# A change to a kernel

A Trainium2 kernel in raw Bass. Each change is traced through the code before it is run; then its result is given, and at the end why.

## The inputs

From the reference program:

~~~python
D_MODEL = 1024
BATCH = 1
SEQ = 1024
DEPTH = 2
DEC_BATCH = 1
DEC_SEQ = 32
PAST_LEN = 2048
CHUNK = 64
HEAD_DIM = 64
A_HEADS = 6
A_KV_HEADS = 2
A_GROUP = A_HEADS // A_KV_HEADS
WINDOW = 128
A_PAST_CHUNKS = WINDOW // CHUNK
B_HEADS = 5
B_PAST_CHUNKS = 8
B_REACH = B_PAST_CHUNKS * CHUNK
B_MAX_REL = 256
B_REL_SIZE = B_MAX_REL + CHUNK
C_HEADS = 5
C_QBLOCK = 128
FORGET_BIAS = 3.0
T5_BUCKETS = 32
T5_MAX_DIST = 128
D_FF = 4 * D_MODEL
ALPHA = (2 * DEPTH) ** 0.25
BETA = (8 * DEPTH) ** -0.25
LN_EPS = 1e-5
RMS_EPS = 1e-6
A_Q_W = A_HEADS * HEAD_DIM
A_KV_W = A_KV_HEADS * HEAD_DIM
B_W = B_HEADS * HEAD_DIM
C_W = C_HEADS * HEAD_DIM
IN_SIZES = (A_Q_W, A_KV_W, A_KV_W, B_W, B_W, B_W, C_W, C_W, C_W, C_HEADS)
IN_W = sum(IN_SIZES)
IN_SPLITS = tuple(sum(IN_SIZES[: i + 1]) for i in range(len(IN_SIZES) - 1))
kernel_name = "hybrid_streaming_encoder_step"
_drawn_inputs = setup_inputs
def setup_inputs(seed: int = 0) -> dict:
    key = jax.random.key(seed)
    ks = jax.random.split(key, 32)
    f32 = jnp.float32
    def nrm(k, shape, s=1.0):
        return s * jax.random.normal(k, shape, f32)
    la = min(WINDOW, PAST_LEN)
    lb = min(B_REACH, PAST_LEN)
    return {
        "x_prompt": nrm(ks[0], (BATCH, SEQ, D_MODEL)),
        "x_sample": nrm(ks[1], (DEC_BATCH, DEC_SEQ, D_MODEL)),
        "cache_a_k": nrm(ks[2], (DEPTH, DEC_BATCH, la, A_KV_HEADS, HEAD_DIM)),
        "cache_a_v": nrm(ks[3], (DEPTH, DEC_BATCH, la, A_KV_HEADS, HEAD_DIM)),
        "cache_b_k": nrm(ks[4], (DEPTH, DEC_BATCH, lb, B_HEADS, HEAD_DIM)),
        "cache_b_v": nrm(ks[5], (DEPTH, DEC_BATCH, lb, B_HEADS, HEAD_DIM)),
        "cache_c_k": nrm(ks[6], (DEPTH, DEC_BATCH, PAST_LEN, C_HEADS, HEAD_DIM)),
        "cache_c_v": nrm(ks[7], (DEPTH, DEC_BATCH, PAST_LEN, C_HEADS, HEAD_DIM)),
        "cache_c_lf": jax.nn.log_sigmoid(nrm(ks[8], (DEPTH, DEC_BATCH, PAST_LEN, C_HEADS)) + FORGET_BIAS),
        "c_prompt": nrm(ks[9], (BATCH, D_MODEL)),
        "c_sample": nrm(ks[10], (DEC_BATCH, D_MODEL)),
        "w_ada": nrm(ks[11], (DEPTH, D_MODEL, 6 * D_MODEL), D_MODEL ** -0.5),
        "b_ada": nrm(ks[12], (DEPTH, 6 * D_MODEL), 0.02),
        "w_in": nrm(ks[13], (DEPTH, D_MODEL, IN_W), D_MODEL ** -0.5),
        "a_sink": nrm(ks[14], (DEPTH, A_HEADS), 0.5),
        "t5_table": nrm(ks[15], (T5_BUCKETS, A_HEADS), 0.5),
        "b_rel": nrm(ks[16], (DEPTH, B_HEADS, B_REL_SIZE), 0.5),
        "b_f": FORGET_BIAS + nrm(ks[17], (DEPTH, C_HEADS), 0.5),
        "g_out": 1.0 + nrm(ks[18], (DEPTH, D_MODEL), 0.05),
        "w_out": nrm(ks[19], (DEPTH, D_MODEL, D_MODEL), BETA * D_MODEL ** -0.5),
        "ln1_g": 1.0 + nrm(ks[20], (DEPTH, D_MODEL), 0.05),
        "ln1_b": nrm(ks[21], (DEPTH, D_MODEL), 0.02),
        "w1": nrm(ks[22], (DEPTH, D_MODEL, D_FF), D_MODEL ** -0.5),
        "w2": nrm(ks[23], (DEPTH, D_FF, D_MODEL), BETA * D_FF ** -0.5),
        "ln2_g": 1.0 + nrm(ks[24], (DEPTH, D_MODEL), 0.05),
        "ln2_b": nrm(ks[25], (DEPTH, D_MODEL), 0.02),
    }
def setup_inputs(seed=0):
    import zlib
    import numpy as np
    out = dict(_drawn_inputs(seed))
    spreads = {}
    factors = {'cache_c_lf': 4.447, 'a_sink': 8.0, 'g_out': 3.925}
    for name, (base, spread) in spreads.items():
        noise = np.random.default_rng([zlib.crc32(name.encode()), seed]).standard_normal(out[name].shape)
        drawn = base * np.exp(spread * noise) if base else spread * noise
        out[name] = jnp.asarray(drawn.astype(out[name].dtype))
    for name, factor in factors.items():
        out[name] = (out[name] * factor).astype(out[name].dtype)
    return out
~~~

## The kernel

This version passes the check below. Parts that the changes do not touch are left out, as marked.

~~~python
import math
from contextlib import ExitStack
import numpy as np
import concourse.bass as bass
from concourse import mybir
F32 = mybir.dt.float32
F32R = mybir.dt.float32r
ALU = mybir.AluOpType
ACT = mybir.ActivationFunctionType
AX_X = mybir.AxisListType.X
P = 128
D = 1024
KT = D // P
DEPTH = 2
SEQ, DEC = 1024, 32
PAST = 2048
T = SEQ + DEC
NPT = SEQ // P
NTT = NPT + 1
NB = 352
HD = 64
AH, AKV, BH, CH = 6, 2, 5, 5
# ... lines 23 to 26 left out
MASKED = -1.0e30
ADA_CH, IN_CH, OUT_CH = 24, 11, 4
# ... lines 29 to 35 left out
EXT_A, EXT_B = 2 * P + 127, 5 * P + 127
def rows_of(t):
    return P if t < NPT else DEC
def build(nc, io):
    scr_o = nc.dram_tensor("scr_o", [T, D], F32, kind="Internal").ap()
    scr_a = nc.dram_tensor("scr_bias_a", [AH, P * EXT_A], F32, kind="Internal").ap()
    scr_b = nc.dram_tensor("scr_bias_b", [BH, P * EXT_B], F32, kind="Internal").ap()
    scr_fp = nc.dram_tensor("scr_forget_prompt", [CH, SEQ], F32, kind="Internal").ap()
    scr_fs = nc.dram_tensor("scr_forget_sample", [CH, PAST + DEC], F32, kind="Internal").ap()
# ... lines 45 to 48 left out
    def at(name, off, shape, dt=F32):
        assert sbase + off + size(shape) <= limit, (name, sbase + off + size(shape), limit)
        return nc.alloc_sbuf_tensor_at(name, shape, dt, offset=sbase + off)
    with ExitStack() as ctx:
        def sem(name):
            return ctx.enter_context(nc.semaphore(name))
        pos = [0]
        def keep(name, shape, dt=F32):
            off = pos[0]
            pos[0] += (size(shape) + 31) // 32 * 32
            return at(name, off, shape, dt)
        ident = keep("ident", [P, P])
        causal = keep("causal", [P, P])
        one = keep("one", [CH, 1])
        c_silu = keep("c_silu", [P, KT, 2])
        join = keep("join", [4, 2])
        c_tmp = keep("c_tmp", [P, KT, 2])
        mods = keep("mods", [P, 48, 2])
        b_ada = keep("b_ada", [P, 48])
        g_out = keep("g_out", [P, KT])
        sink = keep("sink", [P, AH])
        b_f = keep("b_f", [CH, 1])
        q_smp = keep("q_sample", [P, Q_TILES, DEC])
        k_smp = keep("k_sample", [P, K_TILES, DEC])
        stats = keep("stats", [P, 2, 2, 6])
        mv = keep("mean_var", [P, 2, 2])
# ... lines 75 to 84 stand in the diff
        w_lo = [at(f"w_lo{s}", W0 + 32768 + s * 8192, [P, CW], F32R) for s in range(2)]
        U0 = W0 + 49152
        Q0 = U0 + 67584
# ... lines 88 to 113 left out
        extb = at("ext_b_row", W0 + 16384, [BH, EXT_B])
        G0 = W0 + 20480
        g_e, g_u, g_l, g_c = (at(f"gate_{n}", G0 + 4224 * i, [CH, T]) for i, n in enumerate("eulc"))
        c_lf = at("cache_lf", G0 + 16896, [CH, PAST])
        exta = at("ext_a_row", W0 + 20480, [AH, EXT_A])
        onehot = at("t5_onehot", W0 + 24576, [32, EXT_A])
        t5tab = at("t5_table_s", W0 + 28672, [32, AH])
        V0 = Q0 + 14 * T * 4
        ks_hi = [at(f"keys_hi{s}", W0 + 16384 + 4096 * s, [P, SEQ], F32R) for s in range(2)]
        ks_lo = [at(f"keys_lo{s}", W0 + 24576 + 4096 * s, [P, SEQ], F32R) for s in range(2)]
        pt_hi = [at(f"probs_hi{s}", W0 + 32768 + 4096 * s, [P, 8, P], F32R) for s in range(2)]
        pt_lo = [at(f"probs_lo{s}", W0 + 40960 + 4096 * s, [P, 8, P], F32R) for s in range(2)]
        lg = [at(f"logits{s}", A0 + 4096 * s, [P, D]) for s in range(3)]
# ... lines 127 to 132 stand in the diff
        vc_c = at("vc_c", A0, [P, 16, 320])
        kc_b = at("kc_b", A0 + 20480, [P, 4, 320])
        vc_b = at("vc_b", A0 + 25600, [P, 4, 320])
# ... lines 136 to 144 left out
        psum = ctx.enter_context(nc.psum_tensor("psum", [P, 8, 512], F32))
        lin = [psum[:, 0:3, 0:NB], psum[:, 3:6, 0:NB]]
        wide = [psum[:, 2 * i:2 * i + 2, :].rearrange("p a b -> p (a b)") for i in range(4)]
        tr2 = [w.rearrange("p (b c) -> p b c", c=P) for w in wide]
        all_sems = []
        def S(name):
            s = sem(name)
            all_sems.append(s)
            return s
        def load_tables(act):
            nc.scalar.preload_act_table_set("natural_log_exp_and_others")
        class Own:
            def __init__(self, eng, own):
                self.eng, self.own, self.count, self.last = eng, own, {}, None
            def did(self, ins, s=None):
                s = self.own if s is None else s
                ins.then_inc(s, 1)
                self.count[id(s)] = self.count.get(id(s), 0) + 1
                self.last = (s, self.count[id(s)])
            def settle(self):
                self.eng.wait_ge(*self.last)
        pro_ld, pro_step, pro_act, pro_mm, pro_bias = (
            sem("pro_loaded"), sem("pro_steps"), sem("pro_exp"), sem("pro_matmul"), sem("pro_bias_stored"))
        with nc.Block() as block:
            @block.sync
            def _(sp):
# ... lines 171 to 180 left out
                sp.wait_ge(pro_bias, 16 * (AH + 2))
            @block.gpsimd
            def _(pool):
                pool.memset(ident[:], 0.0).then_inc(pro_step, 1)
                pool.memset(causal[:], 0.0).then_inc(pro_step, 1)
# ... lines 186 to 192 left out
            def _(pe):
                pe.wait_ge(pro_ld, 48)
                pe.matmul(psum[0:AH, 0, 0:EXT_A], t5tab[:], onehot[:], start=True, stop=True).then_inc(pro_mm, 1)
            @block.scalar
            def _(act):
                act.wait_ge(pro_ld, 48)
                act.activation(c_silu[:], c_tmp[:], ACT.Exp, scale=-1.0).then_inc(pro_act, 1)
            @block.vector
            def _(dve):
                dve.wait_ge(pro_mm, 1)
                dve.wait_ge(pro_step, 5)
                dve.tensor_copy(exta[:], psum[0:AH, 0, 0:EXT_A]).then_inc(pro_step, 1)
                dve.wait_ge(pro_act, 1)
                dve.tensor_scalar(c_silu[:], c_silu[:], 1.0, None, ALU.add).then_inc(pro_act, 1)
                dve.wait_ge(pro_act, 2)
                dve.reciprocal(c_silu[:], c_silu[:]).then_inc(pro_act, 1)
                dve.wait_ge(pro_act, 3)
                dve.tensor_tensor(c_silu[:], c_silu[:], c_tmp[:], ALU.mult).then_inc(pro_act, 1)
                dve.tensor_tensor(join[:], ident[0:4, 0:2], ident[0:4, 2:4], ALU.add).then_inc(pro_act, 1)
# ... lines 212 to 229 left out
        def sp_weights(sp, l, first, count):
            def load(n, s):
                sp.wait_ge(raw_free, n + 1)
                sp.dma_start(raw[s][:], io["w_all"][l * CHUNKS + (n + IN0)]).then_inc(raw_in[s], 16)
            pairs(sp, first, count, load)
# ... lines 235 to 247 left out
        def three_pass(pe, out, s, cols, a_hi, a_lo):
            n = len(cols)
            for k, c in enumerate(cols):
                for w, a in ((w_hi, a_hi), (w_hi, a_lo), (w_lo, a_hi)):
                    for b in range(3):
                        mm = pe.matmul(out[:, b, :], w[s][:, c:c + P], a[:, k, b * NB:(b + 1) * NB],
# ... lines 254 to 263 left out
        def first_rsqrt(act, s, r, w, count, var_ready, log_done, root_ready):
# ... lines 265 to 267 left out
            act.activation(rs[0:r, s, 2, 0:w], rs[0:r, s, 1, 0:w], ACT.Exp, scale=-0.5).then_inc(root_ready, 1)
# ... lines 269 to 293 left out
        def scale_shift(act, dst, t, r, scale, shift, done):
            c = 0 if t < NPT else 1
            for k in range(KT):
                i = act.activation(dst[:, k, 0:r], dst[:, k, 0:r], ACT.Identity,
                                   bias=mods[:, shift + k, c:c + 1], scale=mods[:, scale + k, c:c + 1])
            i.then_inc(done, 1)
        def turn(pe, dst, src, r, done):
            for k in range(KT):
                mm = pe.transpose(dst[:, k, 0:r], src[0:r, k * P:(k + 1) * P], ident[0:r, 0:r])
            mm.then_inc(done, 1)
# ... lines 304 to 316 left out
        d_kb, d_qb, d_pool, d_mask, d_sc, d_lg, d_nm, d_ex, d_es = (
            S("d_keys_built"), S("d_queries_built"), S("d_pool"), S("d_masked"), S("d_scores"), S("d_logits"),
            S("d_negmax"), S("d_probs"), S("d_sink"))
# ... lines 320 to 326 stand in the diff
                                                 S("e_head_out"), S("e_dve"))
        e_st = S("e_stored")
# ... lines 329 to 349 left out
        heads = []
# ... lines 351 to 372 left out
        with nc.Fori(0, DEPTH) as l:
            with nc.Block() as block:
                @block.sync
                def _(sp):
# ... lines 377 to 383 left out
                    sp.dma_start(sink[:], io["a_sink"][bass.ds(l, 1), :].broadcast_to([P, AH])).then_inc(par_in, 16)
# ... lines 385 to 408 left out
                def _(pe):
                    pe.sem_inc(ada_used, 2)
                    pe.wait_ge(ada_c, 4)
                    with pe.Fori(0, ADA_CH // ADA_SLOTS) as j:
                        for s in range(ADA_SLOTS):
                            pe.wait_ge(ada_lo, ADA_SLOTS * j + (s + 1 + ADA_SLOTS))
                            for k in range(KT):
                                for w in (w_hi, w_lo):
                                    mm = pe.matmul(psum[:, 4 + s % 2, 0:256], c_st[:, k, :],
                                                   w[s % 2][:, k * 256:(k + 1) * 256],
                                                   start=(k == 0 and w is w_hi), stop=(k == KT - 1 and w is w_lo))
                            mm.then_inc(ada_used, 1)
                    def turn_vectors(first, last):
                        for m in range(first, last):
                            c0 = 512 + m * P
                            mm = pe.matmul(psum[:, 6 + (first > 0), 2 * m:2 * m + 2], ada_v[:, c0:c0 + P], join[:],
                                           start=True, stop=True)
                        mm.then_inc(ada_turned, 1)
# ... lines 427 to 436 left out
                def _(act):
# ... lines 438 to 448 left out
                    with act.Fori(0, ADA_CH // ADA_SLOTS) as j:
                        for s in range(ADA_SLOTS):
                            act.wait_ge(ada_in[s], 16 * j + 16)
                            act.wait_ge(ada_used, ADA_SLOTS * j + (s + 1))
                            act.activation(ada_v[:, bass.ds(256 * ADA_SLOTS * j + 256 * s, 256)],
                                           psum[0:4, 4 + s % 2, 0:256], ACT.Copy).then_inc(ada_sum, 1)
                            act.activation(w_hi[s % 2][:], ada_w[s][:], ACT.Copy).then_inc(ada_hi, 1)
# ... lines 456 to 504 left out
            with nc.Block() as block:
# ... lines 506 to 522 left out
                def _(act):
# ... lines 524 to 538 left out
                    act.activation(g_x[:].rearrange("p (b c) -> p b c", c=NB), lin[0][0:CH], ACT.Identity,
                                   bias=b_f[:]).then_inc(b_ev, 1)
            with nc.Block() as block:
                stored = {("k", 0): 0, ("k", 1): 0, ("v", 0): 0, ("v", 1): 0}
                @block.sync
                def _(sp):
# ... lines 545 to 559 left out
                    for t in range(NTT):
                        r, s = rows_of(t), t % 2
                        for kv, ready, src in (("k", c_kev, k_st[s][0:r, :]), ("v", c_vst, v_st[s][0:r, :])):
# ... lines 563 to 568 left out
                            for g, c0, row in parts:
# ... lines 570 to 573 left out
                                dst = io[name][l, 0, row:row + r].rearrange("t h d -> t (h d)")
# ... lines 575 to 582 left out
                    sp.wait_ge(c_scr, 16 * (BH + 4))
# ... lines 584 to 590 left out
                def _(pe):
                    for t in range(NTT):
                        r, s = rows_of(t), t % 2
                        for dst, base, free, done in ((wide[s], Q_TILES, c_kev, c_ktr),
# ... lines 595 to 597 left out
                            for i in range(K_TILES):
                                mm = pe.transpose(dst[0:r, i * P:(i + 1) * P], qkv[:, base + i, t * P:t * P + r], ident[:])
                            mm.then_inc(done, 1)
                @block.scalar
                def _(act):
                    load_tables(act)
                    act.activation(q_smp[:], qkv[:, 0:Q_TILES, SEQ:T], ACT.Copy).then_inc(c_smp, 1)
                    act.activation(k_smp[:], qkv[:, Q_TILES:Q_TILES + K_TILES, SEQ:T], ACT.Copy).then_inc(c_smp, 1)
                    act.wait_ge(c_gdve, 1)
                    act.activation(g_e[:], g_u[:], ACT.Exp, scale=-1.0).then_inc(c_gact, 1)
                    act.wait_ge(c_gdve, 2)
                    act.activation(g_l[:], g_u[:], ACT.Ln).then_inc(c_gact, 1)
                    for t in range(NTT):
                        r, s = rows_of(t), t % 2
                        act.wait_ge(c_vtr, t + 1)
                        act.activation(v_hl[0:r, t, :, 0, :], wide[2 + s][0:r, 0:KVW].rearrange("p (h d) -> p h d", d=HD),
                                       ACT.Copy).then_inc(c_vhi, 1)
# ... lines 615 to 617 left out
                        act.activation(v_st[s][0:r, :], wide[2 + s][0:r, 0:KVW], ACT.Copy).then_inc(c_vst, 1)
                    act.activation(v_smp[:], wide[2 + NPT % 2][0:DEC, 0:KVW], ACT.Copy).then_inc(c_smp, 1)
                @block.vector
                def _(dve):
# ... lines 622 to 651 left out
                    dve.tensor_copy(extb[:, 0:383], extb[:, 383:384].broadcast_to([BH, 383])).then_inc(c_ext, 1)
                    dve.tensor_copy(extb[:, 703:EXT_B], extb[:, 702:703].broadcast_to([BH, EXT_B - 703])).then_inc(c_ext, 1)
                    for t in range(NTT):
# ... lines 655 to 658 left out
                        dve.tensor_copy(k_st[s][0:r, :], wide[s][0:r, 0:KVW]).then_inc(c_kev, 1)
# ... lines 660 to 662 left out
            NH = len(heads)
# ... lines 664 to 668 left out
            items = [(hn, i) for hn in range(NH) for i in reversed(range(NPT))]
            def blocks(n):
                hn, i = items[n]
                nb = min(i + 1, span[heads[hn][0]])
# ... lines 673 to 677 left out
            with nc.Block() as block:
                @block.sync
                def _(sp):
                    def bias(hn):
                        g, h = heads[hn][0:2]
                        if hn >= 2:
                            sp.wait_ge(d_lg, NPT * (hn - 1))
                        if g == "a":
                            dst, src = bias_h[hn % 2][:, 0:2 * P], bass.AP(scr_a.tensor, h * P * EXT_A + 127,
                                                                           [[EXT_A - 1, P], [1, 2 * P]])
                        elif g == "b":
                            dst, src = bias_h[hn % 2][:, 0:5 * P], bass.AP(scr_b.tensor, h * P * EXT_B + 127,
                                                                           [[EXT_B - 1, P], [1, 5 * P]])
                        else:
                            dst, src = bias_h[hn % 2][:], scr_fp[h:h + 1, :].broadcast_to([P, SEQ])
                        sp.dma_start(dst, src).then_inc(d_bias[hn % 2], 16)
                    def double(hn):
# ... lines 695 to 698 left out
                        a = 64 * heads[hn][3]
                        for k in (ks_hi, ks_lo):
                            sp.dma_start(k[m % 2][64 - a:128 - a, :].bitcast(F32), k[m % 2][a:a + 64, :].bitcast(F32)).then_inc(d_kd[m % 2], 16)
                    bias(0)
                    bias(1)
                    double(0)
                    for hn in range(NH):
                        if hn + 1 < NH:
                            double(hn + 1)
# ... lines 708 to 714 stand in the diff
                        sp.wait_ge(d_ost[s], 16 * NH // 2)
# ... lines 716 to 721 stand in the diff
                            if m >= 2:
                                pool.wait_ge(d_sc, NPT * (last_of[m - 2] + 1))
                            k = qkv[a:a + 64, Q_TILES + kt, 0:SEQ]
                            hi = ks_hi[m % 2][a:a + 64, :]
                            own.did(pool.tensor_copy(hi, k))
                            own.settle()
                            own.did(pool.tensor_tensor(ks_lo[m % 2][a:a + 64, :], k, hi.bitcast(F32), ALU.subtract), d_kb)
                        if hn >= 2:
                            pool.wait_ge(d_sc, NPT * (hn - 1))
                        q = qkv[a:a + 64, qt, 0:SEQ]
                        hi = q_st[s][a:a + 64, :]
                        own.did(pool.tensor_copy(hi, q))
                        own.settle()
                        own.did(pool.tensor_tensor(q_st[s][64 - a:128 - a, :], q, hi.bitcast(F32), ALU.subtract), d_qb)
# ... lines 736 to 743 stand in the diff
                        hn, i = items[n]
                        b0, nb = blocks(n)
                        m = key_head[hn]
                        if i == NPT - 1:
# ... lines 748 to 751 left out
                        for c in range(0, nb, 4):
                            w = min(4, nb - c) * P
                            k0 = (b0 + c) * P
# ... lines 755 to 760 stand in the diff
                        pe.wait_ge(d_ex, n + 1)
                        for c in range(0, nb, 4):
# ... lines 763 to 765 left out
                            for b in range(c, min(c + 4, nb)):
                                mm = pe.transpose(psum[:, 4 + g % 2, (b - c) * P:(b - c + 1) * P],
                                                  lg[n % 3][:, b * P:(b + 1) * P], ident[:])
                            mm.then_inc(d_tr, 1)
                    def attend(n):
                        hn, i = items[n]
                        vc = heads[hn][5]
                        b0, nb = blocks(n)
                        pe.wait_ge(d_lo, turns[n + 1])
                        if n >= 2:
                            pe.wait_ge(d_out, n - 1)
                        for b in range(nb):
                            v = v_hl[:, b0 + b, vc // HD].rearrange("p a b -> p (a b)")
                            for p in (pt_hi, pt_lo):
# ... lines 780 to 785 stand in the diff
                            turn_probs(k - 2)
                        if k + 1 < LAST:
# ... lines 788 to 791 left out
                def _(act):
                    load_tables(act)
# ... lines 794 to 807 stand in the diff
                            act.wait_ge(d_pv, n - 1)
                        for c in range(0, nb, 4):
                            g, w = turns[n] + c // 4, min(4, nb - c)
                            act.wait_ge(d_tr, g + 1)
                            act.activation(pt_hi[n % 2][:, c:c + w, :],
                                           psum[:, 4 + g % 2, 0:w * P].rearrange("p (b c) -> p b c", c=P),
                                           ACT.Copy).then_inc(d_hi, 1)
# ... lines 815 to 817 left out
                        if k < LAST:
                            probs(k)
# ... lines 820 to 825 stand in the diff
                        b0, nb = blocks(n)
                        w, s = nb * P, hn % 2
                        if i == NPT - 1:
                            dve.wait_ge(d_bias[s], 16 * (hn // 2 + 1))
# ... lines 830 to 839 stand in the diff
                        if n >= 3:
                            dve.wait_ge(d_tr, turns[n - 2])
                        own.did(dve.tensor_tensor_reduce(lg[n % 3][:, 0:w], wide[n % 2][:, 0:w], bias, 1.0, -3.0e38,
# ... lines 843 to 850 stand in the diff
                            g, w = turns[n] + c // 4, min(4, nb - c)
                            dve.wait_ge(d_hi, g + 1)
                            own.did(dve.tensor_tensor(pt_lo[n % 2][:, c:c + w, :],
                                                      psum[:, 4 + g % 2, 0:w * P].rearrange("p (b c) -> p b c", c=P),
# ... lines 855 to 875 stand in the diff
                        if 2 <= k < LAST + 2:
                            split_probs(k - 2)
# ... lines 878 to 886 left out
            for hd in heads:
                first_chunk.append(first_chunk[-1] + len(chunks(hd)) + 1)
            with nc.Block() as block:
                @block.sync
                def _(sp):
# ... lines 892 to 905 stand in the diff
                        if g == "a":
                            src = bass.AP(scr_a.tensor, h * P * EXT_A + 127, [[EXT_A - 1, DEC], [1, w]])
                        elif g == "b":
                            src = bass.AP(scr_b.tensor, h * P * EXT_B + 127, [[EXT_B - 1, DEC], [1, w]])
                        else:
                            src = scr_fs[h:h + 1, :].broadcast_to([DEC, w])
                        sp.dma_start(bias_s[n % 2][:, 0:w], src).then_inc(e_bias[n % 2], 16)
                    sp.wait_ge(e_out, NH)
                    sp.dma_start(scr_o[SEQ:T, :], o_smp[:]).then_inc(e_st, 16)
                    sp.wait_ge(e_st, 16)
                @block.gpsimd
# ... lines 917 to 922 stand in the diff
                    key_turns.append((kt_b[0:w, q, :], [kc_b[:, b, q * P:q * P + w] for b in range(4)]))
                for q in range(3):
                    for c in range(4):
                        key_turns.append((kt_c[:, q, c * 512:(c + 1) * 512],
# ... lines 927 to 942 stand in the diff
                        q = q_smp[p0:p0 + 64, qt, :]
                        cs = chunks(heads[n])
                        for c in range(len(cs) + 1):
# ... lines 946 to 955 left out
                            pe.matmul(psum[0:DEC, cc % 4, 0:w], q, keys, start=True, stop=True).then_inc(e_sc, 1)
                    def turn_probs(n):
                        g = heads[n][0]
                        nb = cache_w[g] // P
                        pe.wait_ge(e_ex, n + 1)
                        if n >= 1:
                            pe.wait_ge(e_ev, 2 * n)
                        for b in range(nb):
                            pe.transpose(psum[:, 4, b * DEC:(b + 1) * DEC], lg_s[n % 2][:, b * P:(b + 1) * P],
                                         ident[0:DEC, 0:DEC])
                        pe.transpose(psum[0:DEC, 5, 0:DEC], lg_s[n % 2][:, nb * P:nb * P + DEC],
                                     ident[0:DEC, 0:DEC]).then_inc(e_tr, 1)
                    def attend(n):
                        g, h, qt, half, kt, vc, oc = heads[n]
                        nb = cache_w[g] // P
                        pe.wait_ge(e_ev, 2 * n + 2)
                        if n >= 2:
                            pe.wait_ge(e_out, n - 1)
                        out = psum[0:DEC, 6 + n % 2, 0:HD]
                        for b in range(nb):
                            v = {"a": lambda: vc_a[:, vc:vc + HD], "b": lambda: vc_b[:, b, vc - 128:vc - 128 + HD],
                                 "c": lambda: vc_c[:, b, vc - 448:vc - 448 + HD]}[g]()
                            pe.matmul(out, pt_s[n % 2][:, b, :], v, start=(b == 0), stop=False)
# ... lines 979 to 984 stand in the diff
                            turn_probs(k - 1)
                        if k >= 2:
                            attend(k - 2)
# ... lines 988 to 997 stand in the diff
                        c = slice(n % 4, n % 4 + 1)
                        act.wait_ge(e_nm, n + 1)
                        if n >= 4:
                            act.wait_ge(e_den, n - 3)
                        act.activation(lg_s[n % 2][:, 0:w], lg_s[n % 2][:, 0:w], ACT.Exp, bias=nmx[0:DEC, c],
                                       accum_out=den[0:DEC, c]).then_inc(e_ex, 1)
                        if g == "a":
                            act.activation(esk[0:DEC, c], sink[0:DEC, h:h + 1], ACT.Exp, bias=nmx[0:DEC, c]).then_inc(e_es, 1)
                    def read_turned(n):
                        nb = cache_w[heads[n][0]] // P
                        if n >= 2:
                            act.wait_ge(e_pv, n - 1)
                        act.wait_ge(e_tr, n + 1)
                        act.activation(pt_s[n % 2][:, 0:nb, :],
# ... lines 1012 to 1017 stand in the diff
                            read_turned(k - 1)
                @block.vector
                def _(dve):
                    own = Own(dve, e_dve)
                    def logits(n):
                        g, h = heads[n][0:2]
                        cs = chunks(heads[n]) + [(cache_w[g], DEC)]
                        dve.wait_ge(e_bias[n % 2], 16 * (n // 2 + 1))
                        bias = bias_s[n % 2]
                        if g == "c":
                            own.did(dve.tensor_tensor(bias[:, PAST:PAST + DEC], bias[:, PAST:PAST + DEC],
                                                      causal[0:DEC, 0:DEC], ALU.add))
                            own.settle()
# ... lines 1031 to 1041 left out
                        top = sink[0:DEC, h:h + 1] if g == "a" else mx[0:DEC, n % 4, 5:6]
# ... lines 1043 to 1062 left out
            with nc.Block() as block:
# ... lines 1064 to 1075 left out
                def _(pe):
# ... lines 1077 to 1082 left out
                    def chunk(n, s):
                        pe.wait_ge(w_ready, n + 1)
                        for m in range(2):
                            pe.wait_ge(f_ev, 2 * n + (m + 1) - 2 * IN_CH)
# ... lines 1087 to 1089 left out
                def _(act):
# ... lines 1091 to 1101 left out
                    def read(n, s):
                        for m in range(2):
                            act.wait_ge(f_mm, 2 * n + (m + 1) - 2 * IN_CH)
# ... lines 1105 to 1107 left out
                            for b0, b1, c0, c1, c in ((0, 2, 0, NB, 0), (2, 3, 0, SEQ - 2 * NB, 0), (2, 3, SEQ - 2 * NB, NB, 1)):
                                dst = attn_t[:, bass.ds(mt, 1), b0 * NB + c0:(b1 - 1) * NB + c1]\
# ... lines 1110 to 1128 left out
            with nc.Block() as block:
                @block.sync
                def _(sp):
                    sp.dma_start(ln_g[:], io["ln1_g"][bass.ds(l, 1), :].broadcast_to([P, D])).then_inc(g_ln, 16)
                    sp.dma_start(ln_b[:], io["ln1_b"][bass.ds(l, 1), :].broadcast_to([P, D])).then_inc(g_ln, 16)
# ... lines 1134 to 1152 left out
                def _(pe):
                    def back(t):
                        if t >= 2:
                            pe.wait_ge(g_y, t - 1)
                        for k in range(KT):
                            mm = pe.transpose(wide[3 * (t % 2)][0:rows_of(t), k * P:(k + 1) * P],
# ... lines 1159 to 1365 left out
def kernel(x_prompt, x_sample, cache_a_k, cache_a_v, cache_b_k, cache_b_v, cache_c_k, cache_c_v, cache_c_lf,
# ... lines 1367 to 1398 left out
    for name, a in arrays.items():
        a = np.ascontiguousarray(a)
        ins[f"in_{name}"] = a
        io[name] = nc.dram_tensor(f"in_{name}", a.shape, mybir.dt.from_np(a.dtype), kind="ExternalInput").ap()
    for name, shape in _OUT_SHAPES.items():
        io[name] = nc.dram_tensor(f"out_{name}", shape, F32, kind="ExternalOutput").ap()
# ... lines 1405 to 1411 left out
~~~

## The check

Each version is built for the chip and then run in the instruction-level simulator with its race detector on. The run must end, and the outputs must be finite and agree with the reference within bounds. A version can fail by a data race, a semaphore race, a deadlock, NaN or inf, wrong values, a read of memory that it has not written, or a refusal by the build. The simulator fills memory that was never written with NaN and refuses most reads of bytes that still belong to an earlier tile.

## Change 1, to the kernel above

~~~diff
--- before.py
+++ after.py
@@ -75,10 +75,10 @@
         v_smp = keep("v_sample", [DEC, KVW])
         rs = keep("rsqrt_work", [P, 2, 6, 3])
         mx = keep("row_max", [P, 4, 6])
-        nmx = keep("neg_max", [P, 4])
-        den = keep("denominator", [P, 4])
-        esk = keep("exp_sink", [P, 4])
-        rden = keep("inv_denominator", [P, 4])
+        nmx = keep("neg_max", [P, 2 * NPT])
+        den = keep("denominator", [P, 2 * NPT])
+        esk = keep("exp_sink", [P, 2 * NPT])
+        rden = keep("inv_denominator", [P, 2 * NPT])
         W0 = pos[0]
         raw = [at(f"w_raw{s}", W0 + s * 8192, [P, CW]) for s in range(2)]
         w_hi = [at(f"w_hi{s}", W0 + 16384 + s * 8192, [P, CW], F32R) for s in range(2)]
@@ -127,6 +127,8 @@
         q_st = [at(f"queries{s}", V0 + 4096 * s, [P, SEQ], F32R) for s in range(2)]
         bias_h = [at(f"bias{s}", V0 + 8192 + 4096 * s, [P, SEQ]) for s in range(2)]
         o_h = [at(f"o_head{s}", V0 + 16384 + 2048 * s, [P, NPT, HD]) for s in range(2)]
+        ident_r = at("ident_r", V0 + 20480, [P, P], F32R)
+        causal_r = at("causal_r", V0 + 20992, [P, P], F32R)
         junk = at("rms_junk", Q0 + 42240, [P, 384])
         A0 = U0 + 27648
         kc_c = at("kc_c", U0, [P, 16, 384])
@@ -320,7 +322,9 @@
         d_tr, d_hi, d_lo, d_pv, d_den, d_out, d_dve = (
             S("d_turned"), S("d_probs_high"), S("d_probs_low"), S("d_attended"), S("d_inverse"), S("d_head_out"),
             S("d_dve"))
+        d_norm, d_rounded = S("d_head_normed"), S("d_constants_rounded")
         e_ld, e_zero, e_ktr, e_kev = S("e_loaded"), S("e_zeroed"), S("e_cache_turned"), S("e_cache_read")
+        e_ldc = S("e_long_cache_loaded")
         e_bias = [S("e_bias0"), S("e_bias1")]
         e_sc, e_lg, e_nm, e_ex, e_es = S("e_scores"), S("e_logits"), S("e_negmax"), S("e_probs"), S("e_sink")
         e_tr, e_ev, e_pv, e_den, e_out, e_dve = (S("e_turned"), S("e_turned_read"), S("e_attended"), S("e_inverse"),
@@ -708,7 +712,7 @@
                         if hn + 2 < NH:
                             bias(hn + 2)
                         oc = heads[hn][6]
-                        sp.wait_ge(d_out, NPT * (hn + 1))
+                        sp.wait_ge(d_norm, hn + 1)
                         sp.dma_start(scr_o[0:SEQ, oc:oc + HD].rearrange("(i p) c -> p i c", p=P), o_h[hn % 2][:])\
                             .then_inc(d_ost[hn % 2], 16)
                     for s in range(2):
@@ -716,6 +720,14 @@
                 @block.gpsimd
                 def _(pool):
                     own = Own(pool, d_pool)
+                    def normed(hn):
+                        o, s = o_h[hn % 2], hn % 2
+                        pool.wait_ge(d_den, hn + 1)
+                        pool.wait_ge(d_out, NPT * (hn + 1))
+                        inv = rden[:, NPT * s:NPT * (s + 1)].rearrange("p (a b) -> p a b", b=1).broadcast_to([P, NPT, HD])
+                        own.settle()
+                        own.did(pool.tensor_tensor(o[:], o[:], inv, ALU.mult), d_norm)
+                        own.settle()
                     for hn, (g, h, qt, half, kt, vc, oc) in enumerate(heads):
                         a, m, s = 64 * half, key_head[hn], hn % 2
                         if first_of[m] == hn:
@@ -736,8 +748,12 @@
                         if g != "c":
                             w = span[g] * P
                             pool.wait_ge(d_bias[s], 16 * (hn // 2 + 1))
-                            pool.memset(bias_h[s][0:64, w - 64:w], MASKED).then_inc(d_mask, 1)
-                            pool.memset(bias_h[s][64:P, 0:64], MASKED).then_inc(d_mask, 1)
+                            own.did(pool.memset(bias_h[s][0:64, w - 64:w], MASKED), d_mask)
+                            own.did(pool.memset(bias_h[s][64:P, 0:64], MASKED), d_mask)
+                        if hn >= 2:
+                            normed(hn - 2)
+                    normed(NH - 2)
+                    normed(NH - 1)
                 @block.tensor
                 def _(pe):
                     def scores(n):
@@ -755,6 +771,9 @@
                             for k in (ks_hi, ks_lo):
                                 mm = pe.matmul(wide[n % 2][:, c * P:c * P + w], q_st[hn % 2][:, i * P:(i + 1) * P],
                                                k[m % 2][:, k0:k0 + w], start=(k is ks_hi), stop=(k is ks_lo))
+                                if heads[hn][0] == "c" and k is ks_hi and c + 4 >= nb:
+                                    pe.matmul(wide[n % 2][:, i * P:(i + 1) * P], ident_r[:], causal_r[:],
+                                              start=False, stop=False)
                         mm.then_inc(d_sc, 1)
                     def turn_probs(n):
                         b0, nb = blocks(n)
@@ -780,6 +799,7 @@
                                 mm = pe.matmul(psum[:, 6 + n % 2, 0:2 * HD], p[n % 2][:, b, :], v,
                                                start=(b == 0 and p is pt_hi), stop=(b == nb - 1 and p is pt_lo))
                         mm.then_inc(d_pv, 1)
+                    pe.wait_ge(d_rounded, 2)
                     scores(0)
                     for k in range(LAST + 3):
                         if 2 <= k < LAST + 2:
@@ -794,14 +814,17 @@
                     def probs(n):
                         g, h = heads[items[n][0]][0:2]
                         nb = blocks(n)[1]
-                        c = slice(n % 4, n % 4 + 1)
+                        hn, i = items[n]
+                        c = NPT * (hn % 2) + i
+                        c = slice(c, c + 1)
                         act.wait_ge(d_nm, n + 1)
-                        if n >= 4:
-                            act.wait_ge(d_den, n - 3)
+                        if i == NPT - 1 and hn >= 2:
+                            act.wait_ge(d_den, hn - 1)
                         act.activation(lg[n % 3][:, 0:nb * P], lg[n % 3][:, 0:nb * P], ACT.Exp, bias=nmx[:, c],
                                        accum_out=den[:, c]).then_inc(d_ex, 1)
-                        if g == "a":
-                            act.activation(esk[:, c], sink[:, h:h + 1], ACT.Exp, bias=nmx[:, c]).then_inc(d_es, 1)
+                        if g == "a" and i == 0:
+                            c = slice(NPT * (hn % 2), NPT * (hn % 2 + 1))
+                            act.activation(esk[:, c], nmx[:, c], ACT.Exp, bias=sink[:, h:h + 1]).then_inc(d_es, 1)
                     def read_turned(n):
                         nb = blocks(n)[1]
                         if n >= 2:
@@ -820,6 +843,8 @@
                 @block.vector
                 def _(dve):
                     own = Own(dve, d_dve)
+                    dve.tensor_copy(ident_r[:], ident[:]).then_inc(d_rounded, 1)
+                    dve.tensor_copy(causal_r[:], causal[:]).then_inc(d_rounded, 1)
                     def logits(n):
                         hn, i = items[n]
                         g, h = heads[hn][0:2]
@@ -830,10 +855,7 @@
                             if g != "c":
                                 dve.wait_ge(d_mask, 2 * (hn + 1))
                         if g == "c":
-                            own.did(dve.tensor_tensor(bias_h[s][:, i * P:(i + 1) * P], bias_h[s][:, i * P:(i + 1) * P],
-                                                      causal[:], ALU.add))
                             bias = bias_h[s][:, 0:w]
-                            own.settle()
                         else:
                             bias = bias_h[s][:, span[g] * P - w:span[g] * P]
                         dve.wait_ge(d_sc, n + 1)
@@ -843,8 +865,10 @@
                                                          ALU.add, ALU.max, mx[:, n % 4, 0:1]), d_lg)
                         own.settle()
                         top = sink[:, h:h + 1] if g == "a" else mx[:, n % 4, 0:1]
-                        own.did(dve.tensor_scalar(nmx[:, n % 4:n % 4 + 1], mx[:, n % 4, 0:1], top, -1.0,
-                                                  ALU.max, ALU.mult), d_nm)
+                        c = NPT * s + i
+                        if i == NPT - 1 and hn >= 2:
+                            dve.wait_ge(d_ex, n - NPT)
+                        own.did(dve.tensor_scalar(nmx[:, c:c + 1], mx[:, n % 4, 0:1], top, -1.0, ALU.max, ALU.mult), d_nm)
                     def split_probs(n):
                         nb = blocks(n)[1]
                         for c in range(0, nb, 4):
@@ -855,21 +879,21 @@
                                                       pt_hi[n % 2][:, c:c + w, :].bitcast(F32), ALU.subtract), d_lo)
                     def head_out(n):
                         hn, i = items[n]
-                        c = slice(n % 4, n % 4 + 1)
-                        if heads[hn][0] == "a":
-                            dve.wait_ge(d_es, n + 1)
-                            own.did(dve.tensor_tensor(den[:, c], den[:, c], esk[:, c], ALU.add))
-                            own.settle()
-                        own.did(dve.reciprocal(rden[:, c], den[:, c]), d_den)
-                        own.settle()
                         dve.wait_ge(d_pv, n + 1)
                         if i == NPT - 1 and hn >= 2:
                             dve.wait_ge(d_ost[hn % 2], 16 * (hn // 2))
-                        o = o_h[hn % 2][:, i, :]
-                        own.did(dve.tensor_scalar(o, psum[:, 6 + n % 2, 0:HD], rden[:, c], None, ALU.mult))
-                        own.settle()
-                        own.did(dve.scalar_tensor_tensor(o, psum[:, 6 + n % 2, HD:2 * HD], rden[:, c], o,
-                                                         ALU.mult, ALU.add), d_out)
+                        own.did(dve.tensor_reduce(o_h[hn % 2][:, i, :], psum[:, 6 + n % 2, 0:2 * HD]
+                                                  .rearrange("p (a d) -> p d a", a=2), AX_X, ALU.add), d_out)
+                        if i == 0:
+                            c = slice(NPT * (hn % 2), NPT * (hn % 2 + 1))
+                            dve.wait_ge(d_ex, n + 1)
+                            if heads[hn][0] == "a":
+                                dve.wait_ge(d_es, hn + 1)
+                                own.did(dve.tensor_tensor(den[:, c], den[:, c], esk[:, c], ALU.add))
+                                own.settle()
+                            if hn >= 2:
+                                dve.wait_ge(d_norm, hn - 1)
+                            own.did(dve.reciprocal(rden[:, c], den[:, c]), d_den)
                     for k in range(LAST + 3):
                         if k < LAST:
                             logits(k)
@@ -892,14 +916,15 @@
                     def flat(name, b):
                         return io[name][l, 0].rearrange("(b p) h d -> p b (h d)", p=P) if b else \
                             io[name][l, 0].rearrange("p h d -> p (h d)")
-                    sp_weights(sp, l, IN_CH, 2)
                     sp.dma_start(kc_a[:], flat("cache_a_k", 0)).then_inc(e_ld, 16)
                     sp.dma_start(kc_b[:], flat("cache_b_k", 1)).then_inc(e_ld, 16)
-                    sp.dma_start(kc_c[:, :, 64:384], flat("cache_c_k", 1)).then_inc(e_ld, 16)
                     sp.dma_start(vc_a[:], flat("cache_a_v", 0)).then_inc(e_ld, 16)
                     sp.dma_start(vc_b[:], flat("cache_b_v", 1)).then_inc(e_ld, 16)
-                    sp.dma_start(vc_c[:], flat("cache_c_v", 1)).then_inc(e_ld, 16)
                     for n, (g, h, *_r) in enumerate(heads):
+                        if n == 2:
+                            sp.dma_start(kc_c[:, :, 64:384], flat("cache_c_k", 1)).then_inc(e_ldc, 16)
+                            sp.dma_start(vc_c[:], flat("cache_c_v", 1)).then_inc(e_ldc, 16)
+                            sp_weights(sp, l, IN_CH, 2)
                         w = cache_w[g] + DEC
                         if n >= 2:
                             sp.wait_ge(e_lg, first_chunk[n - 1])
@@ -917,6 +942,7 @@
                 def _(pool):
                     pool.memset(kc_c[:, :, 0:64], 0.0).then_inc(e_zero, 1)
                     pool_weights(pool, IN_CH, 2)
+                FIRST_C = AH + BH
                 key_turns = [(kt_a[:, :], [kc_a[:, :]])]
                 for q in range(3):
                     w = min(P, 320 - q * P)
@@ -927,16 +953,18 @@
                                           [kc_c[:, 4 * c + b, q * P:(q + 1) * P] for b in range(4)]))
                 @block.tensor
                 def _(pe):
-                    pe.wait_ge(e_ld, 96)
-                    pe.wait_ge(e_zero, 1)
-                    for g, (dst, srcs) in enumerate(key_turns):
-                        if g >= 2:
-                            pe.wait_ge(e_kev, g - 1)
-                        r = srcs[0].shape[1]
-                        for b, src in enumerate(srcs):
-                            mm = pe.transpose(psum[0:r, 4 + g % 2, b * P:(b + 1) * P], src, ident[:])
-                        mm.then_inc(e_ktr, 1)
-                    pe.wait_ge(e_kev, len(key_turns))
+                    def turn_keys(first, last):
+                        for g in range(first, last):
+                            srcs = key_turns[g][1]
+                            if g >= 2:
+                                pe.wait_ge(e_kev, g - 1)
+                            r = srcs[0].shape[1]
+                            for b, src in enumerate(srcs):
+                                mm = pe.transpose(psum[0:r, 4 + g % 2, b * P:(b + 1) * P], src, ident[:])
+                            mm.then_inc(e_ktr, 1)
+                        pe.wait_ge(e_kev, last)
+                    pe.wait_ge(e_ld, 64)
+                    turn_keys(0, 4)
                     def scores(n):
                         g, h, qt, half, kt, vc, oc = heads[n]
                         p0 = 64 * half
@@ -979,6 +1007,11 @@
                         pe.matmul(out, pt_s[n % 2][0:DEC, 16, :], v_smp[:, vc:vc + HD], start=False, stop=True)\
                             .then_inc(e_pv, 1)
                     for k in range(NH + 2):
+                        if k == FIRST_C:
+                            pe.wait_ge(e_ev, 2 * (k - 1))
+                            pe.wait_ge(e_ldc, 32)
+                            pe.wait_ge(e_zero, 1)
+                            turn_keys(4, len(key_turns))
                         if k < NH:
                             scores(k)
                         if 1 <= k <= NH:
@@ -988,10 +1021,13 @@
                 @block.scalar
                 def _(act):
                     load_tables(act)
-                    for g, (dst, srcs) in enumerate(key_turns):
-                        r = srcs[0].shape[1]
-                        act.wait_ge(e_ktr, g + 1)
-                        act.activation(dst, psum[0:r, 4 + g % 2, 0:len(srcs) * P], ACT.Copy).then_inc(e_kev, 1)
+                    def read_keys(first, last):
+                        for g in range(first, last):
+                            dst, srcs = key_turns[g]
+                            r = srcs[0].shape[1]
+                            act.wait_ge(e_ktr, g + 1)
+                            act.activation(dst, psum[0:r, 4 + g % 2, 0:len(srcs) * P], ACT.Copy).then_inc(e_kev, 1)
+                    read_keys(0, 4)
                     def probs(n):
                         g, h = heads[n][0:2]
                         w = cache_w[g] + DEC
@@ -1012,6 +1048,8 @@
                                        psum[:, 4, 0:nb * DEC].rearrange("p (b c) -> p b c", c=DEC), ACT.Copy).then_inc(e_ev, 1)
                         act.activation(pt_s[n % 2][0:DEC, 16, :], psum[0:DEC, 5, 0:DEC], ACT.Copy).then_inc(e_ev, 1)
                     for k in range(NH + 1):
+                        if k == FIRST_C:
+                            read_keys(4, len(key_turns))
                         if k < NH:
                             probs(k)
                         if k >= 1:
~~~

### Trace

1. Hunks in order.
- `nmx`, `den`, `esk`, `rden` widen from 4 to 16 columns.
- `ident_r` and `causal_r` (F32R) go at V0+20480 and V0+20992.
- New semaphores: `d_norm`, `d_rounded`, `e_ldc`.
- SP waits on `d_norm`, not `d_out`, before storing `o_h`.
- Pool gains `normed`; its mask memsets go through `own.did`.
- PE adds a causal matmul into `wide[n % 2]` for "c" heads and waits on `d_rounded`.
- ACT indexes columns by head parity and tile, with one `esk` per head.
- DVE rounds the constants, drops the causal add, reduces the two output halves, and inverts once per head.
- Sample stage: the c caches load later under `e_ldc`; key turns split 0..3 and 4..15.

2. Space. The kept list is printed in full: ident and causal 1024; one 32, c_silu 64, join 32, c_tmp 64; mods 384, b_ada 192; g_out, sink, b_f 96; q_smp 1024 and k_smp 768 (8 and 6 tiles); stats 96, mv 32, v_smp 3072, rs 160, mx 96. That is 7136, and the four widened tensors now add 256 instead of 128, so W0 is 7392. Q0 is W0+116736. If qkv holds 20 tiles of 4224 bytes it ends at W0+201216, or 208608 in all. Against 212992 that leaves 4384 before `sbase`, whose value is left out, as are some placements. The growth is only 128 bytes.

3. Do the new constants overlay something live? `o_h` ends at V0+16384+4096 = V0+20480, exactly where `ident_r` starts; the pair ends at V0+21504. V0 is 14 tiles past Q0, so this is the V part of qkv (25344 bytes), consumed in the earlier block. Attention reads only query and key tiles below V0. Of the printed placements none meets these bytes in this block.

4. Who fills them? DVE's two `tensor_copy` calls each increment `d_rounded`; PE has `pe.wait_ge(d_rounded, 2)` before `scores(0)`. Output dtype F32R against F32 input is a rounding write, and both matmul operands are F32R.

5. Causal matmul. A matmul gives `lhsT.T @ rhs`, so the identity gives `causal` in its old orientation. Head c, i=7: nb=8; at c=4, `c + 4 >= nb` holds, and columns 896:1024 lie in the bank of c=4. At i=5, nb=6, c=4: the hi matmul covers 512:768 and causal covers 640:768. At i=0: 0:128. Is the accumulation order right? The hi matmul has `start=True`, causal adds with both flags False, and the lo matmul closes. The Trainium skill's PSUM page says a matmul without the first flag adds where the written bits are set, and the hi matmul has just set them on those columns. `mm` remains the lo matmul, so `d_sc` still fires last. Products are 0 or -1e30, finite; exp gives 0. Visible entries receive zero.

6. `nmx` reuse. At n=16 (hn=2, i=7) DVE waits `d_ex >= 8`, so the exps of head 0 are done. But `esk` also reads `nmx[:, 0:8]` after the last exp of an "a" head: could DVE overwrite it? DVE's call lines are partly hidden, though the loop `range(LAST + 3)` fits `head_out(k - 3)`. Then `head_out(7)` ran at k=10, with `dve.wait_ge(d_es, 1)`, before `logits(16)`. That orders the write after the `esk` read.

7. `den` and `esk` reuse. ACT at item 16 waits `d_den >= 1`: DVE's reciprocal for head 0, which follows the `den += esk` add and a settle. At hn=15, item 120, it waits 14, the inverse of head 13. ACT's `esk` read of eight `nmx` columns follows `d_nm >= n + 1`, so all eight exist. The value is exp(nmx + sink), as before. DVE's add follows `d_ex >= n + 1` and `d_es >= hn + 1`, a count of one per "a" head.

8. `head_out`. The rearrange turns [P,128] into [P,64,2]; reducing X gives hi plus lo in [P,64], fp32, with one PSUM input. `d_out` still rises once per item, so PE's `d_out >= n - 1` guard on banks 6 and 7 keeps its meaning. The argument order `AX_X, ALU.add` has no visible counterpart; no printed line contradicts it.

9. `normed`. It waits `d_den >= hn + 1` and `d_out >= 8(hn + 1)`, then multiplies `o_h` by `rden` broadcast [P,8,1] to [P,8,64], all in SBUF, legal on Pool. `own.settle()` waits on the last own increment: `d_mask` or `d_qb`, whose counts match because every increment goes through `own`. DVE rewrites `rden` for head 2 after `d_norm >= 1`, and `o_h` after `d_ost[0] >= 16`. SP stores only after `d_norm >= hn + 1`.

10. Deadlock in the prompt stage? SP trip 0 issues `bias(2)` (`d_lg >= 8`), then waits `d_norm >= 1`. Pool reaches `normed(0)` in iteration 2, after `d_sc >= 8` and bias 2, already issued. DVE finishes head 0 at about k=10; head 1 needs iteration 1's queries and masks, `bias(1)` and the keys of `double(0)`. SP trip 1 then issues `bias(3)` (`d_lg >= 16`).
General trip hn: `double(hn+1)` follows `normed(hn-1)`, in Pool iteration hn+1, which has built those keys. DVE's first `head_out` of hn waits for the store of hn-2, whose `normed` is in Pool iteration hn and needs nothing from head hn's output. The two trailing calls serve 14 and 15. No cycle appears.

11. Removed waits. The dropped settle in the "c" branch only ordered the removed bias write. Bias slots are still released by `d_lg`.

12. Sample loads. Four DMAs raise `e_ld` to 64, the awaited full total. `e_ldc` reaches 32 from two DMAs. Both sums are complete totals, as the Trainium skill's DMA page requires. SP issues the c loads at n=2, before its `e_lg` wait. The weight load behind them waits `raw_free`, formerly awaited at the block's start; its Pool consumer does not wait on the biases.

13. Split turns. `key_turns` has 1+3+12 = 16 entries; c entries start at 4. Does head 11 begin the c heads? DVE waits `d_mask >= 2 * (hn + 1)` on a/b heads, which Pool can only meet if no c head precedes them, so yes. PE at k=11 waits `e_ev >= 20`: `read_turned(9)` at ACT k=10 supplies it after `probs(10)`, whose scores are issued. Banks 4 and 5 are then free. ACT's `read_keys(4, 16)` stands before `probs(11)`, matching PE's order; g=4 needs `e_kev >= 3`, and the end needs 16. `turn_probs(10)` follows that wait. `vc_c` is first read at `attend(11)`, after `e_ldc`. The zeroed columns are guarded by `e_zero`.

14. Weighing: no fault found. The riskiest new access is the rewrite of `nmx` two heads later against the whole-head `esk` read, closed by `dve.wait_ge(d_es, hn + 1)`. Residual doubts are hidden placements and `sbase`. The forecast is a pass.

Verdict before the run: it passes the check (chance of passing: 86 in 100).

### Result

The version passed the check.

## Why change 1 passed

A near version failed with a data race:

~~~text
RaceCondition: Serialization hazard (Pool instruction with Q7 core 0 writing SBUF partitions 64-79 then Pool instruction with Q7 core 4 writing SBUF partitions 64-79): the earlier instruction is Pool instruction #51 and engine Pool is only synchronized with Pool instructions through #48 when the current instruction issues; two Q7 cores both reading, or both writing, the same 16 SBUF partitions at the same time can corrupt data and hang the Pool engine (seen on trn2 hardware). Make the Pool engine wait for the earlier instruction's completion before it issues the current one.
Earlier instruction:
[cut]
~~~

From that version to this one:

~~~diff
--- before.py
+++ after.py
@@ -726,5 +726,7 @@
                         pool.wait_ge(d_out, NPT * (hn + 1))
                         inv = rden[:, NPT * s:NPT * (s + 1)].rearrange("p (a b) -> p a b", b=1).broadcast_to([P, NPT, HD])
-                        pool.tensor_tensor(o[:], o[:], inv, ALU.mult).then_inc(d_norm, 1)
+                        own.settle()
+                        own.did(pool.tensor_tensor(o[:], o[:], inv, ALU.mult), d_norm)
+                        own.settle()
                     for hn, (g, h, qt, half, kt, vc, oc) in enumerate(heads):
                         a, m, s = 64 * half, key_head[hn], hn % 2
@@ -747,6 +749,6 @@
                             w = span[g] * P
                             pool.wait_ge(d_bias[s], 16 * (hn // 2 + 1))
-                            pool.memset(bias_h[s][0:64, w - 64:w], MASKED).then_inc(d_mask, 1)
-                            pool.memset(bias_h[s][64:P, 0:64], MASKED).then_inc(d_mask, 1)
+                            own.did(pool.memset(bias_h[s][0:64, w - 64:w], MASKED), d_mask)
+                            own.did(pool.memset(bias_h[s][64:P, 0:64], MASKED), d_mask)
                         if hn >= 2:
                             normed(hn - 2)
@@ -770,7 +772,7 @@
                                 mm = pe.matmul(wide[n % 2][:, c * P:c * P + w], q_st[hn % 2][:, i * P:(i + 1) * P],
                                                k[m % 2][:, k0:k0 + w], start=(k is ks_hi), stop=(k is ks_lo))
-                        if heads[hn][0] == "c":
-                            pe.wait_ge(d_rounded, 2)
-                            mm = pe.matmul(wide[n % 2][:, i * P:(i + 1) * P], ident_r[:], causal_r[:], start=False, stop=True)
+                                if heads[hn][0] == "c" and k is ks_hi and c + 4 >= nb:
+                                    pe.matmul(wide[n % 2][:, i * P:(i + 1) * P], ident_r[:], causal_r[:],
+                                              start=False, stop=False)
                         mm.then_inc(d_sc, 1)
                     def turn_probs(n):
@@ -798,4 +800,5 @@
                                                start=(b == 0 and p is pt_hi), stop=(b == nb - 1 and p is pt_lo))
                         mm.then_inc(d_pv, 1)
+                    pe.wait_ge(d_rounded, 2)
                     scores(0)
                     for k in range(LAST + 3):
~~~

The delicate place is the new full-width Pool multiply `pool.tensor_tensor(o[:], o[:], inv, ALU.mult)`. In the printed attention loop the other Pool operands cover 64 partitions starting at 0 or 64, so partitions 64-79 always belong to core 0. The multiply starts at partition 0 and covers 128, so core 4 writes 64-79.

The deciding rule follows the message: two Q7 cores must not both read, or both write, the same 16 partitions unless a wait or an explicit drain on Pool has covered the earlier instruction's completion. The Trainium skill's GPSIMD page gives the ground: consecutive Pool instructions are no barrier between cores.

In the near version Pool waited on `d_den` and `d_out` between the memsets and the multiply, but for no completion of a memset. The last wait for a Pool instruction of that iteration covered the query `tensor_copy`; the subtract and two memsets followed. Three instructions past #48 give #51, by this count `pool.memset(bias_h[s][64:P, 0:64], MASKED)`, which starts at partition 64; the later one is the multiply, the only printed write in that loop in which core 4 reaches 64-79. The part of the message shown does not name the pair.

Here the memsets go through `own.did(..., d_mask)`, so `own.last` points at the second memset, and the `own.settle()` before the multiply waits for it. The second `own.settle()` guards the next iteration's 64-partition writes. Before the change the memsets stood without a wait, but no printed Pool operand there was 128 partitions wide. The near version also placed the causal matmul differently; that alone was not run.

On a chip. No chip run of this version is shown, and a pass in the simulator leaves that open.

The trace in hindsight. The forecast was right, but its reasons only partly reach the risk. Step 9 quoted `own.settle()` and checked the semaphore counts, yet never asked which Q7 core writes which partitions; step 14 ranked the `nmx` rewrite as riskiest instead.

Step 9 is false in "the last own increment: `d_mask` or `d_qb`": in `normed(NH - 2)` and `normed(NH - 1)` the opening settle waits on `d_norm`, left by the `normed` call before it, and every closing settle waits on `d_norm` too.

The other numbers recount as written. Step 2 rested on the unprinted `sbase`, step 3 on unprinted placements, step 6 on the hidden `head_out` call; step 8 left the `tensor_reduce` argument order open. The pass settles these for the build and simulator.

To carry over. When a 128-partition Pool instruction is added among Pool instructions that start at partition 64, count the Q7 cores from each operand's start, and check that Pool waits for completion on both sides of it.
